# Output stores and the last expert's second weight loads rescheduled on the GpSimd DMA queue, with an uneven column split for the last expert

A Trainium2 kernel in Tile, reviewed for correctness before it was run.

## The reference

~~~python
import numpy as np
def setup_inputs():
    n_experts, capacity, hidden, expert_hidden = 8, 256, 512, 2048
    return {
        "x": np.random.randn(n_experts, capacity, hidden).astype(np.float32),
        "w1": np.random.randn(n_experts, hidden, expert_hidden).astype(np.float32),
        "w2": np.random.randn(n_experts, expert_hidden, hidden).astype(np.float32),
        "b1": np.random.randn(n_experts, expert_hidden).astype(np.float32),
        "b2": np.random.randn(n_experts, hidden).astype(np.float32),
    }
def reference(x: np.ndarray, w1: np.ndarray, w2: np.ndarray,
              b1: np.ndarray, b2: np.ndarray) -> np.ndarray:
    h = np.matmul(x, w1) + b1[:, np.newaxis, :]
    h = np.maximum(h, 0)
    return (np.matmul(h, w2) + b2[:, np.newaxis, :]).astype(np.float32)
import numpy as _np_drawn
_drawn = setup_inputs
def setup_inputs():
    _np_drawn.random.seed(5911908)
    return _drawn()
~~~

## The kernel before

This version passed the check below.

~~~python
from contextlib import ExitStack
import concourse.bass as bass
import concourse.tile as tile
from concourse import bass_utils, mybir
from concourse.masks import make_identity
from concourse._compat import with_exitstack
@with_exitstack
def kernel_body(
    ctx: ExitStack,
    tc: tile.TileContext,
    x: bass.AP,
    w1: bass.AP,
    w2: bass.AP,
    b1: bass.AP,
    b2: bass.AP,
    out: bass.AP,
):
    nc = tc.nc
    fp32 = mybir.dt.float32
    fp16 = mybir.dt.float16
    E, T, H = x.shape
    M = w1.shape[2]
    P = 128
    nTB = T // P
    nKC = H // P
    nJ = M // P
    HH = H // 2
    LAG = 3
    nXF32 = 2
    def ordered(ins):
        return tc.keep_in_program_order(ins)
    singles = ctx.enter_context(tc.tile_pool(name="singles", bufs=1))
    w1_pool = ctx.enter_context(tc.tile_pool(name="w1", bufs=3))
    w2_pool = ctx.enter_context(tc.tile_pool(name="w2", bufs=3))
    w2t_pool = ctx.enter_context(tc.tile_pool(name="w2t", bufs=1))
    x_pool = ctx.enter_context(tc.tile_pool(name="xp", bufs=4))
    xT_pool = ctx.enter_context(tc.tile_pool(name="xTp", bufs=2))
    hT_pool = ctx.enter_context(tc.tile_pool(name="hT", bufs=LAG + 2))
    out_pool = ctx.enter_context(tc.tile_pool(name="outp", bufs=2))
    psum_x = ctx.enter_context(tc.tile_pool(name="psum_x", bufs=1, space=bass.MemoryType.PSUM))
    psum_h = ctx.enter_context(tc.tile_pool(name="psum_h", bufs=3, space=bass.MemoryType.PSUM))
    psum_o = ctx.enter_context(tc.tile_pool(name="psum_o", bufs=2, space=bass.MemoryType.PSUM))
    ident = singles.tile([P, P], fp32)
    ident16 = singles.tile([P, P], fp16)
    ones1 = singles.tile([1, P], fp16)
    b2_sb = singles.tile([1, E * H], fp16)
    b1_rows = singles.tile([E * 2, M // 2], fp32)
    b1T = singles.tile([P, nJ, E], fp32)
    x16 = [None] * E
    xT = [None] * E
    w1_sb = [None] * E
    w2_sb = [None] * E
    hT = [None] * E
    def load_x(e):
        x16[e] = x_pool.tile([P, nTB, H], fp16, tag="x16", name="x16")
        ordered(nc.gpsimd.dma_start(
            out=x16[e], in_=x[e].rearrange("(p tb) h -> p tb h", tb=nTB)
        ))
    def load_w1(e):
        w1_sb[e] = w1_pool.tile([P, nKC, M], fp16, tag="w1", name="w1sb")
        ordered(nc.gpsimd.dma_start(
            out=w1_sb[e], in_=w1[e].rearrange("(p kc) m -> p kc m", kc=nKC)
        ))
    def load_w2(e):
        src = w2[e].rearrange("(p j) h -> p j h", j=nJ)
        w2_sb[e] = []
        if e < E - 1:
            t = w2_pool.tile([P, nJ, H], fp16, tag="w2", name="w2sb")
            step = nJ if e < E - 2 else nJ // 2
            for lo in range(0, nJ, step):
                ordered(nc.gpsimd.dma_start(out=t[:, lo : lo + step, :], in_=src[:, lo : lo + step, :]))
                w2_sb[e].append((lo, lo + step, 0, H, t[:, lo : lo + step, :]))
            return
        for lo, hi, c0, c1 in (
            (0, 4, 0, H), (4, 8, 0, H), (8, 12, 0, H), (12, 14, 0, H),
            (14, 16, 0, HH), (14, 16, HH, H),
        ):
            t = w2t_pool.tile([P, hi - lo, c1 - c0], fp16, tag=f"w2_{lo}_{c0}", name=f"w2_{lo}_{c0}")
            ordered(nc.gpsimd.dma_start(out=t, in_=src[:, lo:hi, c0:c1]))
            w2_sb[e].append((lo, hi, c0, c1, t))
    def transposes(e):
        pt = psum_x.tile([P, nKC, T], fp16, tag="psx", name="psx")
        for kc in range(nKC):
            for tb in range(nTB):
                ordered(nc.tensor.transpose(
                    out=pt[:, kc, tb * P : (tb + 1) * P],
                    in_=x16[e][:, tb, :].rearrange("p (q kc) -> p q kc", kc=nKC)[:, :, kc],
                    identity=ident16,
                ))
        xT[e] = xT_pool.tile([P, nKC, T], fp16, tag="xT", name="xT")
        nc.vector.tensor_copy(out=xT[e], in_=pt)
    def first_product(e):
        hT[e] = hT_pool.tile([P, nJ, T], fp16, tag="hT", name="hT")
        for j in range(nJ):
            ph = psum_h.tile([P, T], fp32, tag="ph", name="ph")
            for kc in range(nKC):
                ordered(nc.tensor.matmul(
                    out=ph,
                    lhsT=w1_sb[e][:, kc, :].rearrange("p (q j) -> p q j", j=nJ)[:, :, j],
                    rhs=xT[e][:, kc, :],
                    start=(kc == 0),
                    stop=(kc == nKC - 1),
                ))
            nc.scalar.activation(
                out=hT[e][:, j, :],
                in_=ph,
                func=mybir.ActivationFunctionType.Relu,
                bias=b1T[:, j, e : e + 1],
                scale=1.0,
            )
            if j == nJ // 2 and e + 1 < E:
                transposes(e + 1)
    def store(e, po, c0, c1, split):
        w = c1 - c0
        out_sb = out_pool.tile([P, nTB, w], fp32, tag=f"out{w}", name=f"out{w}")
        nc.vector.tensor_copy(out=out_sb[:, 0, :], in_=po[0])
        nc.scalar.copy(out=out_sb[:, 1, :], in_=po[1])
        dst = out[e].rearrange("(p tb) h -> p tb h", tb=nTB)[:, :, c0:c1]
        if split:
            nc.sync.dma_start(out=dst[:, 0, :], in_=out_sb[:, 0, :])
            nc.scalar.dma_start(out=dst[:, 1, :], in_=out_sb[:, 1, :])
        else:
            nc.sync.dma_start(out=dst, in_=out_sb)
    def second_product(e):
        if e < E - 1:
            blocks = [(0, H, psum_o, "po")]
        else:
            blocks = [(0, HH, psum_o, "po"), (HH, H, psum_h, "ph")]
        acc = {}
        for c0, c1, pool, tag in blocks:
            for tb in range(nTB):
                t = pool.tile(
                    [P, c1 - c0], fp32, tag=tag if tag == "ph" else f"{tag}{tb}", name=f"acc{tb}"
                )
                acc[c0, tb] = t
                ordered(nc.tensor.matmul(
                    out=t,
                    lhsT=ones1,
                    rhs=b2_sb[0:1, e * H + c0 : e * H + c1],
                    start=True,
                    stop=False,
                ))
        for lo, hi, p0, p1, t in w2_sb[e]:
            mine = [b for b in blocks if p0 <= b[0] and b[1] <= p1]
            for tb in range(nTB):
                for j in range(lo, hi):
                    for c0, c1, _, _ in mine:
                        ordered(nc.tensor.matmul(
                            out=acc[c0, tb],
                            lhsT=hT[e][:, j, tb * P : (tb + 1) * P],
                            rhs=t[:, j - lo, c0 - p0 : c1 - p0],
                            start=False,
                            stop=(j == nJ - 1),
                        ))
            if hi == nJ:
                for c0, c1, _, _ in mine:
                    store(e, [acc[c0, tb] for tb in range(nTB)], c0, c1, e == E - 1)
    x32 = singles.tile([P, nXF32, nTB, H], fp32)
    for e in range(nXF32):
        (nc.sync if e == 0 else nc.scalar).dma_start(out=x32[:, e], max_dma_last_dim=2048, in_=x[e].rearrange("(p tb) h -> p tb h", tb=nTB))
    nc.scalar.dma_start(out=b1_rows, in_=b1.rearrange("e (s i) -> (e s) i", s=2))
    load_w1(0)
    ordered(nc.gpsimd.dma_start(
        out=b2_sb,
        in_=b2.rearrange("e h -> (e h)").rearrange("(o f) -> o f", o=1),
    ))
    make_identity(nc, ident)
    make_identity(nc, ident16)
    nc.vector.memset(ones1, 1.0)
    for e in range(nXF32):
        x16[e] = x_pool.tile([P, nTB, H], fp16, tag="x16", name="x16")
        nc.vector.tensor_copy(out=x16[e], in_=x32[:, e])
    pb = psum_x.tile([P, nJ, E, 2], fp32, tag="psx", name="pb")
    for j in range(nJ):
        for s in range(2):
            ordered(nc.tensor.matmul(
                out=pb[s * 64 : (s + 1) * 64, j, :, :],
                lhsT=b1_rows.rearrange("r (q j) -> r q j", j=nJ)[:, :, j],
                rhs=ident[0 : 2 * E, 0 : 2 * E],
                start=True,
                stop=True,
            ))
    for s in range(2):
        nc.vector.tensor_copy(
            out=b1T[s * 64 : (s + 1) * 64, :, :], in_=pb[s * 64 : (s + 1) * 64, :, :, s]
        )
    transposes(0)
    loads = []
    for s in range(1, E + LAG):
        if s < E:
            if s >= nXF32:
                loads.append((load_x, s))
            loads.append((load_w1, s))
        if s >= LAG:
            loads.append((load_w2, s - LAG))
    n = 0
    def issue_until(done):
        nonlocal n
        while n < len(loads) and not done():
            loads[n][0](loads[n][1])
            n += 1
    for s in range(E + LAG):
        issue_until(lambda: (
            (min(s + 2, E - 1) < E and w1_sb[min(s + 2, E - 1)] is not None)
            and (s + 2 < LAG or w2_sb[min(s + 2 - LAG, E - 1)] is not None)
        ))
        if s < E:
            first_product(s)
        if s >= LAG:
            second_product(s - LAG)
_INS = ['x', 'w1', 'w2', 'b1', 'b2']
_OUTS = [((8, 256, 512), 'float32')]
def kernel(**inputs):
    import numpy as _np
    import concourse.bacc as _bacc
    import concourse.tile as _tile
    from concourse import mybir as _mybir
    from concourse.bass_utils import run_bass_kernel_spmd as _run
    nc = _bacc.Bacc("TRN2", target_bir_lowering=False, num_devices=1)
    arrays, args = {}, []
    for name in _INS:
        a = _np.ascontiguousarray(inputs[name])
        if a.dtype.kind in "iu":
            a = a.astype(_np.int64)
        arrays[f"in_{name}_dram"] = a
        args.append(nc.dram_tensor(f"in_{name}_dram", a.shape, _mybir.dt.from_np(a.dtype), kind="ExternalInput").ap())
    for i, (shape, dtype) in enumerate(_OUTS):
        dt = _mybir.dt.from_np(_np.dtype(dtype))
        args.append(nc.dram_tensor(f"out_{i}_dram", shape, dt, kind="ExternalOutput").ap())
    with _tile.TileContext(nc) as tc:
        kernel_body(tc, *args)
    r = _run(nc, [arrays], core_ids=[0])
    got = tuple(r.results[0][f"out_{i}_dram"] for i in range(len(_OUTS)))
    return got[0]
~~~

## The change

The change puts the GpSimd DMA traffic after `load_w1(0)` and the `b2` load into one explicit list, `ring`, whose entries carry the earliest loop step at which each may be issued. Results of experts 0 to 6 are parked in `pending` and sent out by `flush` on the same queue, those of experts 0 to 4 between weight loads and those of 5 and 6 after the last one. The last expert's `w2` arrives in eight pieces, with its columns split 320/192 so that the final copy and store are smaller. Output buffering grows to three, and the two tail output tiles get their own space in `singles`.

~~~diff
--- before.py
+++ after.py
@@ -23,10 +23,13 @@
     P = 128
     nTB = T // P
     nKC = H // P
     nJ = M // P
-    HH = H // 2
+    HL = 320
     LAG = 3
+    LATE = (5, 6)
+    RING = (0, 1, 2, 3, 4) + LATE
+    PARTS = {}
     nXF32 = 2
     def ordered(ins):
         return tc.keep_in_program_order(ins)
     singles = ctx.enter_context(tc.tile_pool(name="singles", bufs=1))
@@ -35,9 +38,9 @@
     w2t_pool = ctx.enter_context(tc.tile_pool(name="w2t", bufs=1))
     x_pool = ctx.enter_context(tc.tile_pool(name="xp", bufs=4))
     xT_pool = ctx.enter_context(tc.tile_pool(name="xTp", bufs=2))
     hT_pool = ctx.enter_context(tc.tile_pool(name="hT", bufs=LAG + 2))
-    out_pool = ctx.enter_context(tc.tile_pool(name="outp", bufs=2))
+    out_pool = ctx.enter_context(tc.tile_pool(name="outp", bufs=3))
     psum_x = ctx.enter_context(tc.tile_pool(name="psum_x", bufs=1, space=bass.MemoryType.PSUM))
     psum_h = ctx.enter_context(tc.tile_pool(name="psum_h", bufs=3, space=bass.MemoryType.PSUM))
     psum_o = ctx.enter_context(tc.tile_pool(name="psum_o", bufs=2, space=bass.MemoryType.PSUM))
     ident = singles.tile([P, P], fp32)
@@ -50,8 +53,9 @@
     xT = [None] * E
     w1_sb = [None] * E
     w2_sb = [None] * E
     hT = [None] * E
+    pending = {}
     def load_x(e):
         x16[e] = x_pool.tile([P, nTB, H], fp16, tag="x16", name="x16")
         ordered(nc.gpsimd.dma_start(
             out=x16[e], in_=x[e].rearrange("(p tb) h -> p tb h", tb=nTB)
@@ -63,22 +67,20 @@
         ))
     def load_w2(e):
         src = w2[e].rearrange("(p j) h -> p j h", j=nJ)
         w2_sb[e] = []
-        if e < E - 1:
-            t = w2_pool.tile([P, nJ, H], fp16, tag="w2", name="w2sb")
-            step = nJ if e < E - 2 else nJ // 2
-            for lo in range(0, nJ, step):
-                ordered(nc.gpsimd.dma_start(out=t[:, lo : lo + step, :], in_=src[:, lo : lo + step, :]))
-                w2_sb[e].append((lo, lo + step, 0, H, t[:, lo : lo + step, :]))
-            return
-        for lo, hi, c0, c1 in (
-            (0, 4, 0, H), (4, 8, 0, H), (8, 12, 0, H), (12, 14, 0, H),
-            (14, 16, 0, HH), (14, 16, HH, H),
-        ):
-            t = w2t_pool.tile([P, hi - lo, c1 - c0], fp16, tag=f"w2_{lo}_{c0}", name=f"w2_{lo}_{c0}")
-            ordered(nc.gpsimd.dma_start(out=t, in_=src[:, lo:hi, c0:c1]))
-            w2_sb[e].append((lo, hi, c0, c1, t))
+        t = w2_pool.tile([P, nJ, H], fp16, tag="w2", name="w2sb")
+        step = nJ if e < E - 2 else nJ // 2
+        for lo in range(0, nJ, step):
+            ordered(nc.gpsimd.dma_start(out=t[:, lo : lo + step, :], in_=src[:, lo : lo + step, :]))
+            w2_sb[e].append((lo, lo + step, 0, H, t[:, lo : lo + step, :]))
+    def load_w2_piece(e, lo, hi, c0, c1):
+        t = w2t_pool.tile([P, hi - lo, c1 - c0], fp16, tag=f"w2_{lo}_{c0}", name=f"w2_{lo}_{c0}")
+        src = w2[e].rearrange("(p j) h -> p j h", j=nJ)
+        ordered(nc.gpsimd.dma_start(out=t, in_=src[:, lo:hi, c0:c1]))
+        if w2_sb[e] is None:
+            w2_sb[e] = []
+        w2_sb[e].append((lo, hi, c0, c1, t))
     def transposes(e):
         pt = psum_x.tile([P, nKC, T], fp16, tag="psx", name="psx")
         for kc in range(nKC):
             for tb in range(nTB):
@@ -109,24 +111,32 @@
                 scale=1.0,
             )
             if j == nJ // 2 and e + 1 < E:
                 transposes(e + 1)
+    def flush(e):
+        dst, src = pending.pop(e)
+        ordered(nc.gpsimd.dma_start(out=dst, in_=src))
     def store(e, po, c0, c1, split):
         w = c1 - c0
-        out_sb = out_pool.tile([P, nTB, w], fp32, tag=f"out{w}", name=f"out{w}")
+        pool = out_pool if w == H else singles
+        out_sb = pool.tile([P, nTB, w], fp32, tag=f"out{c0}_{w}", name=f"out{w}")
         nc.vector.tensor_copy(out=out_sb[:, 0, :], in_=po[0])
         nc.scalar.copy(out=out_sb[:, 1, :], in_=po[1])
         dst = out[e].rearrange("(p tb) h -> p tb h", tb=nTB)[:, :, c0:c1]
-        if split:
+        if split and c1 == H:
             nc.sync.dma_start(out=dst[:, 0, :], in_=out_sb[:, 0, :])
             nc.scalar.dma_start(out=dst[:, 1, :], in_=out_sb[:, 1, :])
+        elif e in RING:
+            pending[e] = (dst, out_sb)
         else:
-            nc.sync.dma_start(out=dst, in_=out_sb)
+            step = P // PARTS.get(e, 1)
+            for lo in range(0, P, step):
+                nc.sync.dma_start(out=dst[lo : lo + step], in_=out_sb[lo : lo + step])
     def second_product(e):
         if e < E - 1:
             blocks = [(0, H, psum_o, "po")]
         else:
-            blocks = [(0, HH, psum_o, "po"), (HH, H, psum_h, "ph")]
+            blocks = [(0, HL, psum_o, "po"), (HL, H, psum_h, "ph")]
         acc = {}
         for c0, c1, pool, tag in blocks:
             for tb in range(nTB):
                 t = pool.tile(
@@ -184,31 +194,38 @@
         nc.vector.tensor_copy(
             out=b1T[s * 64 : (s + 1) * 64, :, :], in_=pb[s * 64 : (s + 1) * 64, :, :, s]
         )
     transposes(0)
-    loads = []
-    for s in range(1, E + LAG):
+    ring = []
+    for s in range(1, E + LAG - 1):
         if s < E:
             if s >= nXF32:
-                loads.append((load_x, s))
-            loads.append((load_w1, s))
+                ring.append((s - 2, load_x, (s,)))
+            ring.append((s - 2, load_w1, (s,)))
         if s >= LAG:
-            loads.append((load_w2, s - LAG))
-    n = 0
-    def issue_until(done):
-        nonlocal n
-        while n < len(loads) and not done():
-            loads[n][0](loads[n][1])
-            n += 1
+            ring.append((s - 2, load_w2, (s - LAG,)))
+        if s >= 2 * LAG:
+            ring.append((s - 2, flush, (s - 2 * LAG,)))
+    e = E - LAG - 1
+    for piece in (
+        (0, 4, 0, H), (4, 7, 0, H), (7, 10, 0, H), (10, 12, 0, H),
+        (12, 14, 0, HL), (14, 16, 0, HL), (12, 14, HL, H), (14, 16, HL, H),
+    ):
+        ring.append((0, load_w2_piece, (E - 1,) + piece))
+        if e in RING and e not in LATE:
+            ring.append((e + LAG + 1, flush, (e,)))
+            e += 1
+    for e in LATE:
+        ring.append((e + LAG + 1, flush, (e,)))
     for s in range(E + LAG):
-        issue_until(lambda: (
-            (min(s + 2, E - 1) < E and w1_sb[min(s + 2, E - 1)] is not None)
-            and (s + 2 < LAG or w2_sb[min(s + 2 - LAG, E - 1)] is not None)
-        ))
+        while ring and ring[0][0] <= s:
+            _, put, args = ring.pop(0)
+            put(*args)
         if s < E:
             first_product(s)
         if s >= LAG:
             second_product(s - LAG)
+    assert not ring and not pending
 _INS = ['x', 'w1', 'w2', 'b1', 'b2']
 _OUTS = [((8, 256, 512), 'float32')]
 def kernel(**inputs):
     import numpy as _np
~~~

## The check

The check is the build for the chip, then a run in the instruction-level simulator with its race detector on. The run must end, and the outputs must be finite and agree with the reference within bounds. The ways it can end:

A. it passes
B. a data race: two accesses to the same memory (SBUF, PSUM or DRAM) that nothing orders, a PSUM bank conflict among them
C. a semaphore race: a wait that different increments can meet, or an increment or clear that is not ordered with a wait and can change what the wait sees
D. deadlock or hang: instructions wait on each other for ever, whether the build finds the cycle, the simulator stops, or the run times out
E. NaN or inf turns up in an output or on the way
F. wrong values: finite, but they differ from the reference by more than the check allows
G. a read of memory that was never written or still holds another tile's data, or an access out of bounds
H. the build refuses the kernel: no space, an operand or instruction that the hardware rules do not allow, or a check of the builder such as low-precision accumulation
I. the chip stops the program with an error

## The review, before the run

**Issue order against `pending` (least trusted place).** `flush` does `pending.pop(e)`, so it must run after `store(e)`. The loop drains entries while `ring[0][0] <= s`, before that step's products.
- `store(e)` runs at step e+3.
- The main loop adds `(s - 2, flush, (s - 2 * LAG,))` for s = 6..9, so flush 0..3 run at steps 4..7, each one step after its store.
- After the first piece, `(8, flush, (4,))` is added, and `e` becomes 5. That is in `LATE`, so no more are added there.
- Flush 5 and flush 6 carry 9 and 10, while their stores run at steps 8 and 9.

Every pop finds its key, and `assert not ring and not pending` holds at the end.

**Loads before use.** The ring is popped from its head, so a late head could block a needed load.
- `load_w1(k)` goes out at step k-2, before `first_product(k)`.
- `load_w2(k)` goes out at step k+1, before `second_product(k)` at k+3.
- The first last-expert piece is issued at step 7. The flush of 4 holds the others until step 8. `second_product(7)` runs at step 10, when all eight are in `w2_sb[7]`.

**Slots and deadlock.** The GpSimd DMAs and the PE work are each kept in program order, so a cycle needs a slot whose release comes later in the code.
- w1, 3 slots: load 3 at step 1 needs `first_product(0)` from step 0.
- w2, 3 slots: load k at step k+1 needs `second_product(k-3)` from step k.
- x16, 4 slots: load 4 at step 2 needs `transposes(0)`, and load 5 at step 3 needs `transposes(1)` from `first_product(0)`.
- hT, 5 slots: hT 5 at step 5 needs hT 0, last read at step 3.
- Output, 3 slots: `store(3)` at step 6 needs flush 0 from step 4.
- Each w2t tag has one tile: (lo, c0) gives eight distinct names.

A flush depends only on copies from an earlier step, so no later load behind it feeds it.

**Ordering of the output tile.** VectorE writes `out_sb[:, 0, :]` and ScalarE writes `out_sb[:, 1, :]`. The DMA reads the tracked tile, so Tile supplies both waits, and the release waits for the flush although it is traced a step later. All DRAM destinations are disjoint.

**PSUM.** 1 + 3 + 2×2 = 8 banks, as before. The last expert's four accumulators are 320 columns in po0 and po1 and 192 columns in two `ph` slots, each in its own bank. The bias matmul with `start=True` opens each group and cannot clear another's bits.

**Last-expert coverage.**
- Pieces covering j 0..12 span all columns and pass the `mine` test for both blocks.
- The pieces over 12..14 and 14..16 match exactly one block each, so each block sees j = 0..15 once.
- `hi == nJ` is met once per block, after its last matmul.
- Slices `c0 - p0 : c1 - p0` give 0:320, 320:512, or 0:192, as fits the piece.

The left block takes the `else` path with step 128, so a single full store. The right block takes the split path.

**SBUF space.** Per partition: w1 48 KiB, w2 48, w2t 16, x16 8, xT 4, hT 40, out 12, singles 21.5 + 2.5 + 1.5. The sum is 201.5 KiB, 4 more than before. The Trainium skill's SBUF page gives about 208 KiB usable, so it fits, though with little room.

**Names and build.** No use of `HH` remains. `load_w2` is called only for e ≤ 6. Casting loads stay on GpSimd, and the flush is a plain fp32 copy, legal there. `dst[lo : lo + step]` is an ordinary slice.

**Numerics.** The fp16 operands, fp32 accumulation and summation order over j are unchanged.

Chances: A 93%, B 1%, C 1%, D 2%, E 0.3%, F 0.7%, G 0.5%, H 1%, I 0.5%.
Forecast: A

## The result

The version passed the check. It also gave the right result on a Trainium2 chip.

## An earlier try

An earlier version of this change produced NaN or inf:

~~~text
output 0 (8, 256, 512): relative error nan (under 2e-2 is asked for); farthest at (4, 0, 0): nan for 525.9523315429688; 131072 of 1048576 elements are not finite
~~~

From that version to this one:

~~~diff
--- before.py
+++ after.py
@@ -24,8 +24,11 @@
     nTB = T // P
     nKC = H // P
     nJ = M // P
-    HH = H // 2
+    HL = 320
     LAG = 3
+    LATE = (5, 6)
+    RING = (0, 1, 2, 3, 4) + LATE
+    PARTS = {}
     nXF32 = 2
     def ordered(ins):
         return tc.keep_in_program_order(ins)
@@ -36,7 +39,7 @@
     x_pool = ctx.enter_context(tc.tile_pool(name="xp", bufs=4))
     xT_pool = ctx.enter_context(tc.tile_pool(name="xTp", bufs=2))
     hT_pool = ctx.enter_context(tc.tile_pool(name="hT", bufs=LAG + 2))
-    out_pool = ctx.enter_context(tc.tile_pool(name="outp", bufs=2))
+    out_pool = ctx.enter_context(tc.tile_pool(name="outp", bufs=3))
     psum_x = ctx.enter_context(tc.tile_pool(name="psum_x", bufs=1, space=bass.MemoryType.PSUM))
     psum_h = ctx.enter_context(tc.tile_pool(name="psum_h", bufs=3, space=bass.MemoryType.PSUM))
     psum_o = ctx.enter_context(tc.tile_pool(name="psum_o", bufs=2, space=bass.MemoryType.PSUM))
@@ -65,20 +68,18 @@
     def load_w2(e):
         src = w2[e].rearrange("(p j) h -> p j h", j=nJ)
         w2_sb[e] = []
-        if e < E - 1:
-            t = w2_pool.tile([P, nJ, H], fp16, tag="w2", name="w2sb")
-            step = nJ if e < E - 2 else nJ // 2
-            for lo in range(0, nJ, step):
-                ordered(nc.gpsimd.dma_start(out=t[:, lo : lo + step, :], in_=src[:, lo : lo + step, :]))
-                w2_sb[e].append((lo, lo + step, 0, H, t[:, lo : lo + step, :]))
-            return
-        for lo, hi, c0, c1 in (
-            (0, 4, 0, H), (4, 8, 0, H), (8, 12, 0, H), (12, 14, 0, H),
-            (14, 16, 0, HH), (14, 16, HH, H),
-        ):
-            t = w2t_pool.tile([P, hi - lo, c1 - c0], fp16, tag=f"w2_{lo}_{c0}", name=f"w2_{lo}_{c0}")
-            ordered(nc.gpsimd.dma_start(out=t, in_=src[:, lo:hi, c0:c1]))
-            w2_sb[e].append((lo, hi, c0, c1, t))
+        t = w2_pool.tile([P, nJ, H], fp16, tag="w2", name="w2sb")
+        step = nJ if e < E - 2 else nJ // 2
+        for lo in range(0, nJ, step):
+            ordered(nc.gpsimd.dma_start(out=t[:, lo : lo + step, :], in_=src[:, lo : lo + step, :]))
+            w2_sb[e].append((lo, lo + step, 0, H, t[:, lo : lo + step, :]))
+    def load_w2_piece(e, lo, hi, c0, c1):
+        t = w2t_pool.tile([P, hi - lo, c1 - c0], fp16, tag=f"w2_{lo}_{c0}", name=f"w2_{lo}_{c0}")
+        src = w2[e].rearrange("(p j) h -> p j h", j=nJ)
+        ordered(nc.gpsimd.dma_start(out=t, in_=src[:, lo:hi, c0:c1]))
+        if w2_sb[e] is None:
+            w2_sb[e] = []
+        w2_sb[e].append((lo, hi, c0, c1, t))
     def transposes(e):
         pt = psum_x.tile([P, nKC, T], fp16, tag="psx", name="psx")
         for kc in range(nKC):
@@ -112,26 +113,29 @@
             if j == nJ // 2 and e + 1 < E:
                 transposes(e + 1)
     def flush(e):
-        for dst, src in pending.pop(e, ()):
-            ordered(nc.gpsimd.dma_start(out=dst, in_=src))
+        dst, src = pending.pop(e)
+        ordered(nc.gpsimd.dma_start(out=dst, in_=src))
     def store(e, po, c0, c1, split):
         w = c1 - c0
-        out_sb = out_pool.tile([P, nTB, w], fp32, tag=f"out{w}", name=f"out{w}")
+        pool = out_pool if w == H else singles
+        out_sb = pool.tile([P, nTB, w], fp32, tag=f"out{c0}_{w}", name=f"out{w}")
         nc.vector.tensor_copy(out=out_sb[:, 0, :], in_=po[0])
         nc.scalar.copy(out=out_sb[:, 1, :], in_=po[1])
         dst = out[e].rearrange("(p tb) h -> p tb h", tb=nTB)[:, :, c0:c1]
-        if split:
+        if split and c1 == H:
             nc.sync.dma_start(out=dst[:, 0, :], in_=out_sb[:, 0, :])
             nc.scalar.dma_start(out=dst[:, 1, :], in_=out_sb[:, 1, :])
-        elif e + LAG < E:
-            pending[e] = [(dst, out_sb)]
+        elif e in RING:
+            pending[e] = (dst, out_sb)
         else:
-            nc.sync.dma_start(out=dst, in_=out_sb)
+            step = P // PARTS.get(e, 1)
+            for lo in range(0, P, step):
+                nc.sync.dma_start(out=dst[lo : lo + step], in_=out_sb[lo : lo + step])
     def second_product(e):
         if e < E - 1:
             blocks = [(0, H, psum_o, "po")]
         else:
-            blocks = [(0, HH, psum_o, "po"), (HH, H, psum_h, "ph")]
+            blocks = [(0, HL, psum_o, "po"), (HL, H, psum_h, "ph")]
         acc = {}
         for c0, c1, pool, tag in blocks:
             for tb in range(nTB):
@@ -191,31 +195,36 @@
             out=b1T[s * 64 : (s + 1) * 64, :, :], in_=pb[s * 64 : (s + 1) * 64, :, :, s]
         )
     transposes(0)
-    loads = []
-    for s in range(1, E + LAG):
+    ring = []
+    for s in range(1, E + LAG - 1):
         if s < E:
             if s >= nXF32:
-                loads.append((load_x, s))
-            loads.append((load_w1, s))
+                ring.append((s - 2, load_x, (s,)))
+            ring.append((s - 2, load_w1, (s,)))
         if s >= LAG:
-            loads.append((load_w2, s - LAG))
-            if s >= 2 * LAG:
-                loads.append((flush, s - 2 * LAG))
-    n = 0
-    def issue_until(done):
-        nonlocal n
-        while n < len(loads) and not done():
-            loads[n][0](loads[n][1])
-            n += 1
+            ring.append((s - 2, load_w2, (s - LAG,)))
+        if s >= 2 * LAG:
+            ring.append((s - 2, flush, (s - 2 * LAG,)))
+    e = E - LAG - 1
+    for piece in (
+        (0, 4, 0, H), (4, 7, 0, H), (7, 10, 0, H), (10, 12, 0, H),
+        (12, 14, 0, HL), (14, 16, 0, HL), (12, 14, HL, H), (14, 16, HL, H),
+    ):
+        ring.append((0, load_w2_piece, (E - 1,) + piece))
+        if e in RING and e not in LATE:
+            ring.append((e + LAG + 1, flush, (e,)))
+            e += 1
+    for e in LATE:
+        ring.append((e + LAG + 1, flush, (e,)))
     for s in range(E + LAG):
-        issue_until(lambda: (
-            (min(s + 2, E - 1) < E and w1_sb[min(s + 2, E - 1)] is not None)
-            and (s + 2 < LAG or w2_sb[min(s + 2 - LAG, E - 1)] is not None)
-        ))
+        while ring and ring[0][0] <= s:
+            _, put, args = ring.pop(0)
+            put(*args)
         if s < E:
             first_product(s)
         if s >= LAG:
             second_product(s - LAG)
+    assert not ring and not pending
 _INS = ['x', 'w1', 'w2', 'b1', 'b2']
 _OUTS = [((8, 256, 512), 'float32')]
 def kernel(**inputs):
~~~

## Why

**Every parked store is issued.** `store` no longer sends out the results of experts 0 to 6. It records them with `pending[e] = (dst, out_sb)`, and only `flush(e)` writes them to DRAM. A flush that is never called therefore leaves a whole expert unwritten.

The earlier try shows this. Its list ended with `load_w2` of expert 7 followed by `flush` of 4, both appended at s = 10. Its loop was `while n < len(loads) and not done():`, and `done` looked only at `w1_sb` and `w2_sb`. At step 8 it asked for `w2_sb[7]`, so the loop stopped right after that load, one entry short of the end. At steps 9 and 10 the `min(..., E - 1)` kept asking for the same tile, `done` was true at once, and flush 4 stayed in the list.

The tool text matches: the farthest element is at (4, 0, 0), and 131072 non-finite elements are exactly 256 × 512, one expert. Flushes 0 to 3 came out at steps 5 to 8, carried along by the loads behind them.

The present loop has no such condition. `while ring and ring[0][0] <= s:` drains by step number. The largest key is 10, from flush 6 (`e + LAG + 1`), and the last step is E + LAG - 1 = 10, so the list empties. `assert not ring and not pending` would stop the build if it did not.

**No flush comes before its store.** `store(e)` is traced at step e + 3, after that step's drain. Flushes 0 to 3 carry s - 2 = e + 4, and flushes 4, 5 and 6 carry 8, 9 and 10. Each is one step later than its store. With key e + LAG the pop of flush 4, 5 or 6 would run before the entry existed. `pending.pop(e)` would then raise, where the earlier `pending.pop(e, ())` would have dropped the store silently (not run).

**Slots and queue order.** The GpSimd DMAs are issued in code order, so a flush sits behind loads that wait for slots. Every such load waits for work placed earlier in code. At step 4, `load_w1(6)` needs `first_product(3)` from step 3, and `load_w2(3)` needs `second_product(0)` from step 3. Only then comes flush 0. Its tile's slot is next wanted by `store(3)` at step 6. No waiter precedes its holder, so no cycle forms. Tile's tracking of `out_sb` orders the VectorE and ScalarE copies before the DMA, and the DMA before the slot's next use.

**The last expert's columns.** A piece feeds a block only if `p0 <= b[0] and b[1] <= p1`. The split pieces use the same `HL` as `blocks`, so each block receives j = 0 to 15 once and meets `hi == nJ` once, after its last matmul. Had the pieces kept 256 while the blocks used 320, the left pieces would match nothing: j = 12 to 15 would be missing there, and with no match at `hi == nJ` the left block would never be stored (not run).

**PSUM and SBUF.** The accumulators are 1280 and 768 bytes per partition, each in its own bank. The bias matmul's `start=True` therefore clears no other group's bits. SBUF comes to 201.5 KiB per partition, and the build accepted it.

**Not settled.** The earlier try also differs in `HL`, `bufs`, tags, the last expert's pieces and the route of the stores of experts 5 and 6. No run changes the drain loop alone, though the count and position leave little room for another cause. Nothing shown says whether `bufs=3` is needed for correctness: by the step numbers, two slots would also form no cycle (not run). No timing is shown.

## On a chip

The chip gave the right result, so what a simulator pass would have left open about values is answered for the run reported. Time stays open: the Trainium skill's page "SBUF — State Buffer" says DMAs issued from GpSimd can stall for lack of descriptors while VectorE holds the shared port, and seven experts' stores now go that way; no time is shown.

## The review in hindsight

The review was right. The deciding step was its first one: it treated `pending` as the least trusted place, listed the step of each flush against the step of each store, and closed the count with "`assert not ring and not pending` holds at the end." The earlier try failed at just that point, with flush 4 left in the list. The review also followed the head-blocking of the list, noting that flush 4 holds the remaining `w2` pieces until step 8 and that all eight are present by step 10. No conclusion in it turned out wrong; `load_w1(1)`, with key -1, goes out at step 0 rather than at step k-2, still before its use.

## What to carry to other kernels

When a store is deferred into a work list, check that the list is empty after the last pass and that no condition about other items in it can end the draining early; entries behind the last item that such a condition asks for are lost. Write out the step of each deferred store and of the code that creates it, and let a missing key or a leftover entry stop the build. In the simulator, which fills memory that was never written with NaN, a count of non-finite elements equal to one whole block of the output is a reason to look first for a store that was never issued.
